# A change to a kernel

A Trainium2 kernel in raw Bass. Each change is traced through the code before it is run; then its result is given, and at the end why.

## The inputs

From the reference program:

~~~python
D_MODEL = 1024
BATCH = 1
SEQ = 256
DEPTH = 2
HEAD_DIM = 64
ROT_DIM = HEAD_DIM // 4
ROPE_THETA = 500000.0
EPS = 1e-6
Q_BLOCK = 128
A_HEADS = 4
IDX_HEADS = 8
IDX_DIM = 64
INDEX_TOPK = 256
B_HEADS = 4
MOBA_BLOCK = 256
MOBA_TOPK = 3
MOBA_Q_CHUNK = 16
C_HEADS = 4
C_VDIM = 2 * HEAD_DIM
D_FF = 2816
WIDTH_A = A_HEADS * HEAD_DIM
WIDTH_B = B_HEADS * HEAD_DIM
WIDTH_C = C_HEADS * C_VDIM
MIX_WIDTH = WIDTH_A + WIDTH_B + WIDTH_C
IN_SPLITS = (A_HEADS * HEAD_DIM, HEAD_DIM, HEAD_DIM, IDX_HEADS * IDX_DIM, IDX_DIM, IDX_HEADS,
             B_HEADS * HEAD_DIM, B_HEADS * HEAD_DIM, B_HEADS * HEAD_DIM,
             C_HEADS * 2 * HEAD_DIM, C_HEADS * 2 * HEAD_DIM, C_HEADS * C_VDIM,
             D_MODEL, D_MODEL, D_MODEL)
IN_WIDTH = sum(IN_SPLITS)
SSD_EXPAND = 2
SSD_D_INNER = SSD_EXPAND * D_MODEL
SSD_HEAD_DIM = 64
SSD_HEADS = SSD_D_INNER // SSD_HEAD_DIM
SSD_GROUPS = 4
SSD_HPG = SSD_HEADS // SSD_GROUPS
SSD_STATE = 128
SSD_CONV = 4
SSD_CHUNK = 128
def setup_inputs(seed=0):
    out = dict(first_inputs(seed))
    for name, value in second_inputs(seed + 1).items():
        if name != "x":
            out[name + "_2"] = value
    return out
def setup_inputs(seed=0):
    import zlib
    import numpy as np
    out = dict(_drawn_inputs(seed))
    spreads = {}
    factors = {'diff_subln_g': 3.215,
     'ln_ffn1_2': 5.673,
     'ln_mix_2': 3.231,
     'conv_b_2': 4.037,
     'ssd_norm_2': 19.364,
     'q_lora_norm_2': 8.0,
     'kv_lora_norm_2': 8.0,
     'q_norm_2': 8.0,
     'k_norm_2': 8.0,
     'ln_ffn2_2': 6.806,
     'd_skip_2': 8.0}
    for name, (base, spread) in spreads.items():
        noise = np.random.default_rng([zlib.crc32(name.encode()), seed]).standard_normal(out[name].shape)
        drawn = base * np.exp(spread * noise) if base else spread * noise
        out[name] = __import__('jax').numpy.asarray(drawn.astype(out[name].dtype))
    for name, factor in factors.items():
        out[name] = (out[name] * factor).astype(out[name].dtype)
    return out
~~~

## The kernel

This version passes the check below. Parts that the changes do not touch are left out, as marked.

~~~python
import concourse.bass as bass
from concourse import mybir
import numpy as np
import contextlib
F32 = mybir.dt.float32
F32R = mybir.dt.float32r
I32 = mybir.dt.int32
ALU = mybir.AluOpType
ACT = mybir.ActivationFunctionType
AX = mybir.AxisListType
T, DM, DF = 256, 1024, 2816
NP = DF // 256
NS, NR = 3, 3
# ... lines 14 to 19 left out
CUT = {0: 4, 1: 2}
# ... lines 21 to 37 stand in the diff
for _l in range(2):
    PHASES += [("ffn", _l, 2), ("mix2", _l, 0), ("ffn", _l, 3)]
# ... lines 40 to 52 left out
    def then_inc(self, sem, n):
        return self
class Lane:
# ... lines 56 to 59 left out
    def done(self, *name):
        self.n += 1
        if name:
            assert self.eng is not None or name not in self.names, name
            self.names[name] = self.n
        return self.sem, 1
    def also(self, *name):
        self.names[name] = self.n
    def last(self):
        return self.sem, self.n
    def wait_ge(self, sem, n):
        if self.held.get(id(sem), 0) < n:
            self.held[id(sem)] = n
            if self.eng is not None:
                self.eng.wait_ge(sem, n)
    def matmul(self, o, l, r, start, stop):
        return self.eng.matmul(o, l, r, start=start, stop=stop) if self.eng else Said()
    def transpose(self, o, v, ident):
        return self.eng.transpose(o, v, ident) if self.eng else Said()
    def activation(self, o, v, f, **kw):
        return self.eng.activation(o, v, f, **kw) if self.eng else Said()
    def tensor_tensor(self, o, a, b, op):
        return self.eng.tensor_tensor(o, a, b, op) if self.eng else Said()
    def tensor_scalar(self, o, a, s1, s2, op0, op1=None):
# ... lines 84 to 86 left out
    def stt(self, o, a, s, b, op0, op1):
        return self.eng.scalar_tensor_tensor(out=o, in0=a, scalar=s, in1=b, op0=op0, op1=op1) if self.eng else Said()
# ... lines 89 to 99 left out
    def max(self, o, v):
        return self.eng.max(o, v) if self.eng else Said()
    def match_replace(self, o, m, v, x):
        return self.eng.match_replace(o, m, v, x) if self.eng else Said()
    def dma_start(self, o, v):
        return self.eng.dma_start(o, v) if self.eng else Said()
class Task:
    def __init__(self, what, key, banks=(), bufs=()):
        self.what, self.key, self.banks, self.bufs = what, key, banks, bufs
class Steps:
    def __init__(self, n):
        self.before, self.after = [[] for _ in range(n)], [[] for _ in range(n)]
        self.asked = []
# ... lines 113 to 120 stand in the diff
                t.banks = tuple((n + i) % 4 for i in range(m))
                n += m
        return self
# ... lines 124 to 128 left out
FT_AT = (23, 1)
# ... lines 130 to 138 stand in the diff
    add(2, 1, "qi")
    add(3, 1, "tr", ("qi", 0), 1)
    add(3, 1, "tr", ("qi", 2), 1)
# ... lines 142 to 161 left out
    for kind, x, s, nm, tn, av in HEADS1:
        k = 1 if kind == "c" else 2
        pt = tuple((m + i) % 3 for i in range(k))
        before = [key for key, _ in had][-2:-1]
        last = [key for key, own in had if set(own) & set(pt)][-1:]
# ... lines 167 to 178 left out
    for h in range(4):
# ... lines 180 to 186 stand in the diff
    add(2, 0, "ev", "cq")
# ... lines 188 to 202 left out
    at = {}
    for s, (kind, j) in enumerate(mix2_tiles()):
# ... lines 205 to 251 left out
    for kind, j in MIX2:
# ... lines 253 to 256 left out
    last, n, out = {b: -1 for b in range(4, 8)}, 0, {}
    order = [("cq", 0), ("dkv", 0)]
    for kind, j in MIX2:
        order += [(kind, 2 * j), (kind, 2 * j + 1)] if kind == "ukv" else [(kind, j)]
    for key in order:
        if key[0] in ("xbc", "z"):
# ... lines 263 to 271 left out
def build(nc, I, consts, out, phases=PHASES):
# ... lines 273 to 276 left out
    def sb(name, shape, dt, off=None):
        size = (int(np.prod(shape[1:])) * mybir.dt.size(dt) + 31) // 32 * 32
        if off is None:
            off = where[0]
            where[0] += size
        return nc.alloc_sbuf_tensor_at(name, shape, dt, offset=1152 + off)
    PE, SC, VE, GP, SP = (Lane(sem(n)) for n in ("pe_done", "act_done", "dve_done", "pool_done", "sp_done"))
    known = {}
    def at(*name):
        return known[name] if known else (PE.sem, 1)
    ST = sb("ST", [128, NS, 2048], F32)
    WH = sb("WH", [128, NR, 2048], F32R)
    WL = sb("WL", [128, NR, 2048], F32R)
    XHL = sb("XHL", [128, 8, 2, T], F32R)
    XH, XL = XHL[:, :, 0, :], XHL[:, :, 1, :]
    X = sb("X", [128, 2, DM], F32)
    R2 = where[0]
    RH = sb("RH", [128, 16, T], F32R)
    RL = sb("RL", [128, 16, T], F32R)
    C = sb("C", [128, NCONST], F32)
    GC = sb("GC", [128, 4, 128], F32)
    RBC = sb("RBC", [128, T], F32)
    SM = sb("SM", [128, 320], F32)
# ... lines 300 to 302 left out
    ARENA = where[0]
    PS = ctx.enter_context(nc.psum_tensor("PS", [128, 8, 512], F32))
    def ar(name, shape, off, dt=F32):
        return sb(name, shape, dt, ARENA + off)
# ... lines 307 to 311 left out
    SS, SD, RR, RH2 = SM[:, 0:2], SM[:, 2:4], SM[:, 4:6], SM[:, 6:8]
    EPSC, HALFPI, SUBG, LE, GKQ = SM[:, 8:9], SM[:, 9:10], SM[:, 10:12], SM[:, 12:16], SM[:, 16:18]
    col = [18]
# ... lines 315 to 327 stand in the diff
    SQ = ar("SQ", [128, 2, 512], 32768)
    T1, T2 = ar("T1", [128, 2, 8, 16], 36864), ar("T2", [128, 2, 8, 16], 37888)
    QTA, KTA = ar("QTA", [128, 2, T], 38912), ar("KTA", [128, 1, T], 40960)
    QTB, KTB = ar("QTB", [128, 2, T], 41984), ar("KTB", [128, 2, T], 44032)
# ... lines 332 to 374 left out
    QKS, QKD, RQK, NRQ = small(32), small(32), small(32), small(16)
    SSM, RSC = small(2), small(2)
    assert col[0] <= 320
    plan, T0 = [], []
# ... lines 379 to 390 left out
        for what, i in FFN:
# ... lines 392 to 422 left out
        for kind, j in MIX2:
# ... lines 424 to 442 left out
    for kind, l, j in phases:
        T0.append(len(plan))
        if kind == "ffn":
            plan_ffn(l, j)
        elif kind == "mix1":
            plan_mix1(l)
# ... lines 449 to 457 stand in the diff
    s_st = [sem(f"st{i}_landed") for i in range(NS)]
    s_cut = {i: [sem(f"tile{i}_part{j}_landed") for j in range(n)] for i, n in CUT.items()}
    s_gain, s_x = sem("gains_landed"), [sem("x0_landed"), sem("x1_landed")]
    s_ident, s_const, s_out = sem("ident_landed"), sem("const_landed"), sem("out_stored")
# ... lines 462 to 464 left out
    landed, rounds = {}, [0] * NS
# ... lines 466 to 484 left out
    for gi, g in enumerate(groups):
# ... lines 486 to 490 left out
    NCONSTS = 16 * (1 + sum(len(g) for g in groups[1:]) + 8)
    def gcol(name, i=0):
        gi, r = rows[name]
        return GC[:, gi, r + i:r + i + 1]
    def gain(p, k):
        kind, l, j = phases[p]
# ... lines 497 to 504 left out
    OUT0 = {"mix1": 29, "mix2": 50}
# ... lines 506 to 508 left out
    TURNS = {"qi": (0, 0, 4, QTI), "ki": (1, 384, 1, KTI), "qa": (1, 0, 2, QTA), "ka": (1, 256, 1, KTA),
             "qb": (0, 0, 2, QTB), "kb": (0, 256, 2, KTB), "qc": (1, 0, 4, QTC), "kc": (0, 0, 4, KTC)}
    HEADS = {"misc": (1, 5, ((0, 4, 0), (4, 1, 1))), "qkb": (0, 8, ((0, 4, 2), (4, 4, 3))), "qc": (1, 8, ((0, 8, 4),)),
             "kc": (0, 8, ((0, 8, 5),))}
    GO = {"ffn": 33, "mix1": 33, "mix2": 54}
    def of(t):
        return slice(t * 128, (t + 1) * 128)
    def half(n):
        return slice(n * 512, (n + 1) * 512)
# ... lines 518 to 522 left out
    def x_left(p, own, h):
# ... lines 524 to 530 stand in the diff
            if b in freed:
                PE.wait_ge(*at(*freed[b]))
    def turn_x(e, p, own, h):
        src = X if not own else MG if phases[p][0] == "mix1" else M1
        for k in range(4 * h, 4 * h + 4):
            b = XBANKS[own][k]
            clear(b)
            for t in range(2):
                if own:
                    e.wait_ge(*at("m", p, t, k // 4))
                else:
                    x_ready(e, p, t, k // 4)
                m = e.transpose(PS[:, b, of(t)], src[:, t, k * 128:(k + 1) * 128], ident)
            m.then_inc(*e.done("xt", p, own, k))
            freed[b] = ("xl", p, own, k)
    def turn_gains(e, gi, b):
        clear(b)
        n = nrows[gi]
        e.transpose(PS[:, b, 0:n], ROWS[0:n, gi, :], ident[0:n, 0:n]).then_inc(*e.done("gt", gi))
        freed[b] = ("gc", gi)
    def r_row(e, p, b):
        clear(b)
        e.wait_ge(*at("rr", p))
        for t in range(2):
# ... lines 555 to 560 stand in the diff
            wh, wl = view(WH, tile), view(WL, tile)
# ... lines 562 to 589 stand in the diff
                if s == 0 and k == 3:
                    turn_x(e, p, "", 1)
                if tile in CUT:
                    e.wait_ge(*at("lo", tile, k * CUT[tile] // 8))
# ... lines 594 to 603 left out
    def wide(e, tile, hi, lo, ks, banks, first, last, cols, off=0):
        wh, wl = view(WH, tile), view(WL, tile)
# ... lines 606 to 612 left out
    def first_tile(e, p, banks, cols):
        for k in range(4):
# ... lines 615 to 617 left out
            wh, wl = view(WH, T0[p]), view(WL, T0[p])
# ... lines 619 to 624 left out
    def square_out(e, p, s):
        j = s - OUT0[phases[p][0]]
        h, n = j // 2, j % 2
        tile, banks = T0[p] + s, OBANKS[j % 2]
        wh, wl = view(WH, tile), view(WL, tile)
# ... lines 630 to 649 left out
    def tensor_qk(e, b, hh, qT, kT):
        r = slice(64 * hh, 64 * hh + 64)
        e.matmul(PS[:, b, 0:128], qT[r, 0:128], kT[r, 0:128], True, True)
        return e.matmul(PS[:, b, 128:384], qT[r, 128:256], kT[r, 0:256], True, True)
    def tensor_task1(e, p, w):
# ... lines 655 to 664 stand in the diff
            for c in range(c0, min(c0 + 2, n)):
# ... lines 666 to 668 left out
            m.then_inc(*e.done("tr", p, name, c0))
# ... lines 670 to 725 left out
            e.wait_ge(*at("lo", tile))
# ... lines 727 to 783 left out
        what, key, banks = w.what, w.key, w.banks
# ... lines 785 to 923 left out
            e.wait_ge(*at("lo", tile))
# ... lines 925 to 996 left out
    def tensor_program(e):
# ... lines 998 to 1002 left out
        for p, (kind, l, j) in enumerate(phases):
            if kind == "ffn":
                tensor_ffn(e, p)
            elif kind == "mix1":
# ... lines 1007 to 1009 left out
# ... lines 1010 to 1020 stand in the diff
        e.activation(WH[:, i, j * m:(j + 1) * m], ST[:, i, j * m:(j + 1) * m], ACT.Copy).then_inc(*e.done("hi", i, j))
    def gains_at(p):
        kind, l, j = phases[p]
        return rows["norm_g" if kind == "mix1" or kind == "ffn" and j < 2 else
                    "ln_mix" if kind == "mix2" else ("ln_ffn1", "ln_ffn2")[j - 2]][0]
    def split_x_hi(e, p, own, h):
# ... lines 1027 to 1030 left out
        for k in range(4 * h, 4 * h + 4):
            e.wait_ge(*at("xt", p, own, k))
            e.activation(XH[:, k, :], PS[:, XBANKS[own][k], 0:256], ACT.Copy,
                         scale=0.5 if own else gain(p, k)).then_inc(*e.done("xh", p, own, k))
    def rms(e, p):
        for t in range(2):
# ... lines 1037 to 1039 left out
            e.activation(JK[:, :], X[:, t, :], ACT.Square, accum_out=SS[:, t:t + 1]).then_inc(*e.done())
        e.wait_ge(*e.last())
        e.activation(SD, SS, ACT.Sqrt, bias=EPSC, scale=1.0 / DM).then_inc(*e.done("sd", p))
    def scalar_tables(e):
        e.wait_ge(*at("le"))
        e.activation(LE, LE, ACT.Exp).then_inc(*e.done("lexp"))
        for blk, (RC, RS, nf) in enumerate(((RC1, RS1, 8), (RC2, RS2, 32))):
# ... lines 1047 to 1078 stand in the diff
                    split_x_hi(e, p + 1, "", 0)
            else:
                weights_hi(e, t0 + s + 2)
# ... lines 1082 to 1093 stand in the diff
        if j == 0:
            split_x_hi(e, p, "o", 1)
        if j == 3 and p + 1 < len(phases):
            split_x_hi(e, p + 1, "", 0)
    def scalar_task1(e, p, w):
        what, key, banks = w.what, w.key, w.banks
# ... lines 1100 to 1114 left out
        elif what == "gate":
# ... lines 1116 to 1118 left out
            for t in range(2):
                e.activation(G3[:, key // 2, t, half(key % 2)], PS[:, b + t, :], ACT.Tanh,
                             scale=RH2[:, t:t + 1]).then_inc(*e.done("ev", p, key, t))
# ... lines 1122 to 1203 left out
        what, key, banks = w.what, w.key, w.banks
# ... lines 1205 to 1323 left out
        elif what in ("gate2", "gate1"):
# ... lines 1325 to 1384 left out
    def scalar_program(e):
# ... lines 1386 to 1391 left out
        for p, (kind, l, j) in enumerate(phases):
            if kind == "ffn":
                scalar_ffn(e, p)
            elif kind == "mix1":
                scalar_mix1(e, p)
            else:
                scalar_mix2(e, p)
# ... lines 1399 to 1407 stand in the diff
        c = slice(j * m, (j + 1) * m)
        e.wait_ge(*at("hi", i, j))
# ... lines 1410 to 1418 stand in the diff
            e.stt(XL[:, k, :], PS[:, XBANKS[own][k], 0:256], 0.5 if own else gain(p, k), XH[:, k, :].bitcast(F32),
                  ALU.mult, ALU.subtract).then_inc(*e.done("xl", p, own, k))
    def rms_end(e, p):
# ... lines 1422 to 1425 left out
        e.tensor_scalar(RH2, RR, 0.5, None, ALU.mult).then_inc(*e.done("rh2", p))
# ... lines 1427 to 1429 left out
        e.tensor_copy(RBC[:, :], PS[:, b, 0:256]).then_inc(*e.done("rbc", p))
    def gains_end(e, gi, b):
        e.wait_ge(*at("gt", gi))
        e.tensor_copy(GC[:, gi, 0:nrows[gi]], PS[:, b, 0:nrows[gi]]).then_inc(*e.done("gc", gi))
# ... lines 1434 to 1455 left out
    def vector_tables_end(e):
        e.wait_ge(*at("lexp"))
        for l in range(2):
            e.tensor_tensor(LNEG[:, l:l + 1], LE[:, 2 * l + 1:2 * l + 2], LE[:, 2 * l:2 * l + 1],
                            ALU.subtract).then_inc(*e.done())
        e.wait_ge(*e.last())
        for l in range(2):
            e.tensor_scalar(LNEG[:, l:l + 1], LNEG[:, l:l + 1], float(LAM0[l]), None, ALU.subtract).then_inc(*e.done("lam", l))
        for blk, (RC, RS, nf) in enumerate(((RC1, RS1, 8), (RC2, RS2, 32))):
            e.wait_ge(*at("cos", blk))
            e.tensor_scalar(RS[:, :, 0:nf], RS[:, :, nf:2 * nf], -1.0, None, ALU.mult).then_inc(*e.done())
# ... lines 1467 to 1526 stand in the diff
        h4 = U[u][:, :, 0:nh * 64].rearrange("p t (h d) -> p t h d", d=64)
        e.wait_ge(*at("hr", p, key))
        e.tensor_tensor(h4, h4, HR[:, 0:2 * nh].rearrange("p (t h) -> p t h", t=2).unsqueeze(3).to_broadcast([128, 2, nh, 64]),
                        ALU.mult).then_inc(*e.done("hmul", p, key))
        e.wait_ge(s_const, NCONSTS)
# ... lines 1532 to 1536 left out
    def rope1(e, p, u, h0, n):
# ... lines 1538 to 1540 left out
        e.wait_ge(*at("rope_tables", 0))
# ... lines 1542 to 1546 left out
        e.tensor_tensor(h4, a, b, ALU.add).then_inc(*e.done())
# ... lines 1548 to 1556 stand in the diff
                e.tensor_scalar(GC[:, 1 + i, 0:120], GC[:, 1 + i, 0:120], 0.5, None, ALU.mult).then_inc(*e.done())
                e.tensor_scalar(SUBG[:, i:i + 1], gcol("subln", i), float(1.0 - LAM0[i]), None, ALU.mult).then_inc(*e.done())
            e.also("gains")
        elif what == "ev":
            j, name = key
            b, cols = (4, 6)[j % 2] + 1, M1COLS[name]
            e.wait_ge(*at("tile", T0[p] + (1, 3, 5, 6, 8, 10, 12)[j]))
# ... lines 1564 to 1660 left out
        elif what == "ft":
            c = 4 + key
            e.wait_ge(*at("oh", p, c))
            e.stt(RL[:, c, :], PS[:, banks[0], 0:256], SUBG[:, l:l + 1], RH[:, c, :].bitcast(F32), ALU.mult,
                  ALU.subtract).then_inc(*e.done("ol", p, c))
# ... lines 1666 to 1676 stand in the diff
            residual(e, p, 0, 1, 2)
# ... lines 1678 to 1684 stand in the diff
                vector_tail(e, p, s)
                continue
            for w in MIX1S.before[s]:
                vector_task1(e, p, w)
            if s == 0:
# ... lines 1690 to 1696 stand in the diff
# ... lines 1697 to 1752 left out
        what, key, banks = w.what, w.key, w.banks
# ... lines 1754 to 1961 left out
    def vector_mix2(e, p):
        for s in range(54):
# ... lines 1964 to 1973 left out
            if s == 0:
# ... lines 1975 to 1981 stand in the diff
                vector_task2(e, p, w)
            if s in (45, 49):
                n = (s - 45) // 4
                for t in range(2):
                    v = G1[:, t, half(n)]
                    e.wait_ge(*at("tile", T0[p] + s))
                    e.wait_ge(*at("gate1", p, n, t))
                    e.stt(v, v, 1.0, PS[:, 4 + 2 * n + t, :], ALU.add, ALU.mult).then_inc(*e.done("g", p, t, n))
# ... lines 1990 to 1992 left out
    def vector_program(e):
# ... lines 1994 to 2000 left out
        for p, (kind, l, j) in enumerate(phases):
            if kind == "ffn":
                vector_ffn(e, p)
            elif kind == "mix1":
# ... lines 2005 to 2013 stand in the diff
            e.wait_ge(*at("ev", p, "qi", 1))
            rope1(e, p, 0, 0, 8)
            e.also("rope", p, "qi")
# ... lines 2017 to 2023 left out
        elif what == "hm":
            u, nh, _ = HEADS[key]
# ... lines 2026 to 2037 left out
    def pool_mix1(e, p):
        for s in range(33):
# ... lines 2040 to 2046 stand in the diff
            if s == 26:
                for n in range(2):
                    for t in range(2):
                        e.wait_ge(*at("g", p, 1, t, n))
                        e.tensor_tensor(MG[:, t, half(n)], MG[:, t, half(n)], G3[:, 1, t, half(n)],
                                        ALU.add).then_inc(*e.done("m1", p, t, n))
    def pool_task2(e, p, w):
        what, key = w.what, w.key
# ... lines 2055 to 2103 left out
        elif what == "gated":
# ... lines 2105 to 2111 left out
                e.tensor_tensor(SQS[:, :, :], SQS[:, :, :], SQT[:, :, :], ALU.add).then_inc(*e.done("sqs", p, key))
# ... lines 2113 to 2133 stand in the diff
                pool_mix2(e, p)
    def load_tile(e, i):
        k, cols, pieces = plan[i]
# ... lines 2137 to 2142 stand in the diff
    def load_part(e, i, j):
        k, cols, pieces = plan[i]
# ... lines 2145 to 2158 left out
        for gi in range(1, 4):
# ... lines 2160 to 2163 left out
        l, what = j // 4, j % 4
# ... lines 2165 to 2194 left out
    def sync_program(e):
# ... lines 2196 to 2205 left out
        for i in range(NS, NT):
            load_tile(e, i)
            for j in range(2 * (i - NS), 2 * (i - NS) + 2):
                if j < NCONSTS // 16:
# ... lines 2210 to 2225 stand in the diff
        lane.begin(None)
        program(lane)
    for lane, _ in programs:
        known.update({name: (lane.sem, n) for name, n in lane.names.items()})
    with ctx:
        with nc.Block() as block:
            @block.sync
            def _(e):
# ... lines 2234 to 2236 left out
            def _(e):
# ... lines 2238 to 2240 left out
            def _(e):
# ... lines 2242 to 2244 left out
            def _(e):
# ... lines 2246 to 2248 left out
            def _(e):
# ... lines 2250 to 2274 left out
~~~

## The check

Each version is built for the chip and then run in the instruction-level simulator with its race detector on. The run must end, and the outputs must be finite and agree with the reference within bounds. A version can fail by a data race, a semaphore race, a deadlock, NaN or inf, wrong values, a read of memory that it has not written, or a refusal by the build. The simulator fills memory that was never written with NaN and refuses most reads of bytes that still belong to an earlier tile.

## Change 1, to the kernel above

~~~diff
--- before.py
+++ after.py
@@ -21,17 +21,18 @@
 PIECES = {"ident": (0, 128), "cmask": (128, 384), "tri": (512, 128), "sel": (640, 32), "inv1": (672, 8),
           "inv2": (680, 32), "ones": (712, 128)}
 NCONST = 840
-FFN = [("g", 0), ("u", 0), ("g", 1), ("u", 1)]
-for _i in range(2, NP):
-    FFN += [("g", _i), ("u", _i), ("d", _i - 2)]
-FFN += [("d", NP - 2), ("d", NP - 1)]
+FFN = [(_w, _i) for _i in range(NP) for _w in ("g", "u")] + [("d", _i) for _i in range(NP)]
 UP_AT = {i: FFN.index(("u", i)) for i in range(NP)}
 GATE_AT = {i: FFN.index(("g", i)) for i in range(NP)}
+DOWN = 2 * NP
+HIDDEN_AT = [max(UP_AT[i] + 1, 3) for i in range(NP - 1)] + [UP_AT[NP - 1] + 2]
+PRODUCTS = (("m1", 0, "q", 1, 0), ("m2", 2, "q", 3, 1), ("m3", 6, "q", 2, 3), ("m6", 5, "t", 2, 6), ("m5", 3, "t", 0, 4),
+            ("m7", 4, "t", 1, 5), ("m4", 1, "t", 3, 2))
+MBANK = {_n: _b for _n, _, _, _, _b in PRODUCTS}
 MIX2 = [("xbc", 0), ("uq", 0), ("gate2", 0), ("uq", 1), ("uq", 2), ("ukv", 0), ("uq", 3), ("ukv", 1), ("xbc", 1),
         ("xbc", 2), ("gate2", 1), ("xbc", 3), ("xbc", 4), ("xbc", 5), ("xbc", 6), ("xbc", 7), ("xbc", 8), ("xbc", 9),
         ("xbc", 10), ("xbc", 11), ("mla", 0), ("mla", 1), ("z", 0), ("z", 1), ("z", 2), ("gate1", 0), ("z", 3),
         ("gate1", 1), ("z", 4), ("z", 5), ("z", 6), ("z", 7)]
-FFN_POOL, MIX1_POOL, MIX2_POOL = (), (), ()
 PHASES = []
 for _l in range(2):
     PHASES += [("ffn", _l, 0), ("mix1", _l, 0), ("ffn", _l, 1)]
@@ -113,8 +114,7 @@
     def add(self, step, where, what, key=None, nbanks=0, bufs=()):
         t = Task(what, key, nbanks, bufs)
         (self.before if where == 0 else self.after)[step].append(t)
-    def close(self):
-        n = 0
+    def close(self, n=0):
         for s in range(len(self.before)):
             for t in self.before[s] + self.after[s]:
                 m = t.banks
@@ -130,9 +130,6 @@
 def mix1_steps():
     S = Steps(33)
     add = S.add
-    add(0, 0, "setup", 1, 1)
-    add(0, 1, "setup", 2, 1)
-    add(1, 0, "setup", 3, 1)
     add(1, 1, "gains")
     for j, (s, name) in enumerate(((2, "qi"), (4, "misc"), (6, "qkb"), (7, "vb"), (9, "qc"), (11, "kc"), (13, "vc"))):
         add(s, 0, "ev", (j, name))
@@ -180,7 +177,7 @@
         add(*FT_AT, "ft", h, 1)
     for j in range(6):
         add(15 + 2 * j, 0, "gate", j)
-    return S.close()
+    return S.close(3)
 def mix2_steps():
     S = Steps(54)
     add = S.add
@@ -315,13 +312,20 @@
     def small(n):
         col[0] += n
         return SM[:, col[0] - n:col[0]]
-    ROWS, LP, LQ = ar("ROWS", [128, 4, 128], 0), ar("LP", [128, 2, 4, 64], 20480), ar("LQ", [128, 4, 64], 24576)
-    POS, POF = ar("POS", [128, 4], 28672, I32), ar("POF", [128, 4], 28704)
-    ANG = [ar("ANG0", [128, 3, 2, 8], 28736), ar("ANG1", [128, 3, 2, 32], 28992)]
-    GS, US = ar("GS", [128, 2, 2, T], 2048), ar("US", [128, 2, 2, T], 2048 + 4096)
-    GB, UB = ar("GB", [128, 2, T], 32768), ar("UB", [128, 2, T], 32768 + 2048)
-    HB = RH[:, :, :].rearrange("p (a b) t -> p a b t", b=2)
-    HL = RL[:, :, :].rearrange("p (a b) t -> p a b t", b=2)
+    ROWS, LP, LQ = ar("ROWS", [128, 4, 128], 0), ar("LP", [128, 2, 4, 64], 8192), ar("LQ", [128, 4, 64], 10240)
+    POS, POF = ar("POS", [128, 4], 11264, I32), ar("POF", [128, 4], 11296)
+    ANG = [ar("ANG0", [128, 3, 2, 8], 11328), ar("ANG1", [128, 3, 2, 32], 11520)]
+    GS = [ar(f"GS{i}", [128, 2, T], a)[:, :, :] for i, a in enumerate((79872, 18432))]
+    EB = ar("EB", [128, 2, T], 81920)
+    HPLACE = [R2 + 3584 * (8 - i) if i < 9 else ARENA + 32768 + 3584 * (10 - i) for i in range(NP)]
+    H8 = [sb(f"H8_{i}", [128, 1024], F32, a)[:, :] for i, a in enumerate(HPLACE)]
+    HL = [sb(f"HL{i}", [128, 1024], F32R, a)[:, 128:] for i, a in enumerate(HPLACE)]
+    HH = [ar(f"HH{i}", [128, 896], 40448 + 3584 * i, F32R)[:, :] for i in range(NP)]
+    TS = [ar(f"TS{i}", [128, 2048], 8192 * i)[:, :] for i in range(3)]
+    TL = [ar(f"TL{i}", [128, 2048], 8192 * i, F32R)[:, :] for i in range(3)]
+    TH = [ar("TH0", [128, 2048], 24576, F32R)[:, :]]
+    TH += [XHL[:, 4 * i:4 * i + 4].rearrange("p k a t -> p (k a t)") for i in range(2)]
+    UM = TS[2][:, 0:512]
     G3 = ar("G3", [128, 3, 2, DM], 0)
     U = [ar("U0", [128, 2, 512], 24576)[:, :, :], ar("U1", [128, 2, 512], 28672)[:, :, :]]
     MG = ar("MG", [128, 2, DM], 24576)
@@ -449,9 +453,7 @@
         else:
             plan_mix2(l)
     NT = len(plan)
-    POOLED = set()
-    for p, (kind, l, j) in enumerate(phases):
-        POOLED |= {T0[p] + s for s in {"ffn": FFN_POOL, "mix1": MIX1_POOL, "mix2": MIX2_POOL}[kind]}
+    SUMMED = {T0[p] + DOWN + i: (p, i) for p, (kind, _, _) in enumerate(phases) if kind == "ffn" for i in range(NP)}
     def view(W, i):
         k, cols, _ = plan[i]
         return W[:, i % NR, 0:k * cols].rearrange("p (k c) -> p k c", c=cols)
@@ -524,7 +526,7 @@
         if own:
             return T0[p] + {"mix1": 24, "mix2": 41}[phases[p][0]]
         kind = phases[p - 1][0]
-        return T0[p - 1] + (UP_AT[NP - 1] if kind == "ffn" else OUT0[kind] + 1 + 2 * h)
+        return T0[p - 1] + (DOWN + NP - 1 if kind == "ffn" else OUT0[kind] + 1 + 2 * h)
     freed = {}
     def clear(*banks):
         for b in banks:
@@ -555,6 +557,21 @@
             m = e.matmul(PS[:, b, of(t)], RR[:, t:t + 1].to_broadcast([128, 128]), ident, True, True)
         m.then_inc(*e.done("rrow", p))
         freed[b] = ("rbc", p)
+    def tensor_product(e, p, i, name, a, kind, c, b):
+        tile = T0[p] + DOWN + i
+        c = slice(c * 512, (c + 1) * 512)
+        if kind == "q":
+            wh, wl = WH[:, tile % NR, c], WL[:, tile % NR, c]
+        else:
+            wh, wl = TH[i % 3][:, c], TL[i % 3][:, c]
+            e.wait_ge(*at("tl", p, i))
+        e.wait_ge(*at("hl", p, i))
+        if i == 0:
+            clear(b)
+        fh, fl = HH[i][:, of(a)], HL[i][:, of(a)]
+        e.matmul(PS[:, b, :], fh, wh, i == 0, False)
+        e.matmul(PS[:, b, :], fh, wl, False, False)
+        return e.matmul(PS[:, b, :], fl, wh, False, i == NP - 1)
     def tensor_ffn(e, p):
         for s, (what, i) in enumerate(FFN):
             tile = T0[p] + s
@@ -562,28 +579,28 @@
             if tile not in CUT:
                 e.wait_ge(*at("lo", tile))
             if what == "d":
-                last = i == NP - 1
-                e.wait_ge(*at("hl", p, i))
-                for n in range(2):
-                    for t in range(2):
-                        b = 2 * n + t
-                        if i == 0:
-                            clear(b)
-                        for k in range(2):
-                            fh, fl = HB[:, i % 4, k, of(t)], HL[:, i % 4, k, of(t)]
-                            e.matmul(PS[:, b, :], fh, wh[:, k, half(n)], i == 0 and k == 0, False)
-                            e.matmul(PS[:, b, :], fh, wl[:, k, half(n)], False, False)
-                            m = e.matmul(PS[:, b, :], fl, wh[:, k, half(n)], False, last and k == 1)
-                        if last:
-                            m.then_inc(*e.done("o", p, t, n))
-                            freed[b] = ("x", p, t, n)
-                        elif n * t:
-                            m.then_inc(*e.done("tile", tile))
-                        if last and n == 1 and t == 0 and p + 1 < len(phases):
-                            turn_x(e, p + 1, "", 0)
-                if last:
-                    e.also("tile", tile)
+                if i < NP - 2:
+                    for name, a, kind, c, b in PRODUCTS:
+                        m = tensor_product(e, p, i, name, a, kind, c, b)
+                    m.then_inc(*e.done("tile", tile))
+                elif i == NP - 2:
+                    e.wait_ge(*at("lo", tile + 1))
+                    for name, a, kind, c, b in PRODUCTS:
+                        for j in (i, i + 1):
+                            m = tensor_product(e, p, j, name, a, kind, c, b)
+                        m.then_inc(*e.done(name, p))
+                        if name == "m3":
+                            e.also("tile", tile)
+                            e.also("tile", tile + 1)
+                    freed.update({0: ("um", p), 1: ("x", p, 1, 1), 2: ("x", p, 0, 1), 3: ("x3", p), 4: ("x", p, 1, 0),
+                                  5: ("x7", p), 6: ("um", p)})
+                    if p + 1 < len(phases):
+                        turn_x(e, p + 1, "", 0)
                 continue
+            if p == 0 and s == 18:
+                e.wait_ge(s_const, NCONSTS)
+                for gi in range(1, 4):
+                    turn_gains(e, gi, gi - 1)
             b = 4 + 2 * (what == "u")
             clear(b, b + 1)
             for k in range(8):
@@ -655,10 +672,7 @@
         what, key, banks = w.what, w.key, w.banks
         first = p == 1
         clear(*banks)
-        if what == "setup" and first:
-            e.wait_ge(s_const, NCONSTS)
-            turn_gains(e, key, banks[0])
-        elif what == "tr":
+        if what == "tr":
             name, c0 = key
             u, a, n, _ = TURNS[name]
             e.wait_ge(*at("rope", p, name))
@@ -1010,11 +1024,11 @@
     def weights_hi(e, i):
         if i >= NT:
             return
-        n = plan[i][0] * plan[i][1]
+        a, n = 512 if i in SUMMED else 0, plan[i][0] * plan[i][1]
         if i >= NR:
             e.wait_ge(*at("tile", i - NR))
         e.wait_ge(*landed[i])
-        e.activation(WH[:, i % NR, 0:n], ST[:, i % NS, 0:n], ACT.Copy).then_inc(*e.done("hi", i))
+        e.activation(WH[:, i % NR, a:n], ST[:, i % NS, a:n], ACT.Copy).then_inc(*e.done("hi", i))
     def weights_hi_part(e, i, j):
         m = plan[i][0] * plan[i][1] // CUT[i]
         e.wait_ge(s_cut[i][j], 16)
@@ -1047,32 +1061,43 @@
             e.wait_ge(*at("angle", blk))
             e.activation(RS[:, :, nf:2 * nf], ANG[blk][:, 0], ACT.Sin).then_inc(*e.done("sin", blk))
             e.activation(RC[:, :, 0:nf], ANG[blk][:, 2], ACT.Sin, scale=-1.0, bias=HALFPI).then_inc(*e.done("cos", blk))
+    def sums_hi(e, p, i):
+        e.wait_ge(*at("ts", p, i))
+        if i in (1, 2):
+            e.wait_ge(*at("tile", T0[p] + UP_AT[NP - 1]))
+        elif i > 2:
+            e.wait_ge(*at("tile", T0[p] + DOWN + i - 3))
+        e.activation(TH[i % 3], TS[i % 3], ACT.Copy).then_inc(*e.done("th", p, i))
+    def hidden_hi(e, p, i):
+        e.wait_ge(*at("s4", p, i))
+        e.activation(HH[i], H8[i][:, 128:], ACT.Copy).then_inc(*e.done("hh", p, i))
     def scalar_ffn(e, p):
         t0 = T0[p]
         for s in range(len(FFN)):
             for i in range(NP):
-                if s == max(UP_AT[i] + 2, 4):
-                    e.wait_ge(*at("m", p, i))
-                    if i >= 4:
-                        e.wait_ge(*at("tile", t0 + FFN.index(("d", i - 4))))
-                    e.activation(HB[:, i % 4], US[:, i % 2], ACT.Copy).then_inc(*e.done("hh", p, i))
-            for i in range(NP):
                 if s == UP_AT[i] + 1:
                     e.wait_ge(*at("tile", t0 + UP_AT[i]))
-                    if i:
-                        e.wait_ge(*at("us", p, i - 1))
-                    e.activation(UB[:, :, :], PS[:, 6:8, 256:512], ACT.Copy).then_inc(*e.done("ub", p, i))
+                    e.wait_ge(*at("gs", p, i))
+                    e.activation(EB[:, :, :], PS[:, 6:8, 256:512], ACT.Copy).then_inc(*e.done("ub", p, i))
                 if s == GATE_AT[i] + 1:
                     e.wait_ge(*at("tile", t0 + GATE_AT[i]))
                     if i:
-                        e.wait_ge(*at("gs", p, i - 1))
-                    e.activation(GB[:, :, :], PS[:, 4:6, 256:512], ACT.Copy).then_inc(*e.done("gb", p, i))
+                        e.wait_ge(*at("us", p, i - 1))
+                    e.activation(EB[:, :, :], PS[:, 4:6, 256:512], ACT.Copy).then_inc(*e.done("gb", p, i))
             if s == 0 and p == 0:
                 split_x_hi(e, p, "", 1)
                 for j in range(CUT[1]):
                     weights_hi_part(e, 1, j)
                 weights_hi(e, 2)
                 rms(e, p)
+            elif s == DOWN:
+                sums_hi(e, p, 1)
+                weights_hi(e, t0 + s + 2)
+            elif s == len(FFN) - 2:
+                weights_hi(e, t0 + s + 2)
+                e.wait_ge(*at("m1", p))
+                e.wait_ge(*at("tile", t0 + DOWN + NP - 3))
+                e.activation(UM, PS[:, MBANK["m1"], :], ACT.Copy, scale=0.5).then_inc(*e.done("uv", p))
             elif s == len(FFN) - 1:
                 weights_hi(e, t0 + s + 2)
                 if p + 1 < len(phases):
@@ -1082,12 +1107,18 @@
                 if s == 0:
                     split_x_hi(e, p, "", 1)
                     rms(e, p)
-            if p == 0 and s == 24:
+            if s == DOWN - 2:
+                sums_hi(e, p, 0)
+            if p == 0 and s == 17:
                 scalar_tables(e)
             for i in range(NP):
                 if s == max(UP_AT[i] + 1, 3):
                     e.wait_ge(*at("gg", p, i))
-                    e.activation(GS[:, i % 2], GS[:, i % 2], ACT.Silu).then_inc(*e.done("silu", p, i))
+                    e.activation(GS[i % 2], GS[i % 2], ACT.Silu).then_inc(*e.done("silu", p, i))
+                if s == HIDDEN_AT[i] + 2:
+                    hidden_hi(e, p, i)
+            if DOWN <= s < len(FFN) - 2:
+                sums_hi(e, p, s + 2 - DOWN)
     def scalar_tail(e, p, s):
         j = s - OUT0[phases[p][0]]
         weights_hi(e, T0[p] + s + 2)
@@ -1399,9 +1430,9 @@
     def weights_lo(e, i):
         if i >= NT:
             return
-        n = plan[i][0] * plan[i][1]
+        a, n = 512 if i in SUMMED else 0, plan[i][0] * plan[i][1]
         e.wait_ge(*at("hi", i))
-        e.tensor_tensor(WL[:, i % NR, 0:n], ST[:, i % NS, 0:n], WH[:, i % NR, 0:n].bitcast(F32),
+        e.tensor_tensor(WL[:, i % NR, a:n], ST[:, i % NS, a:n], WH[:, i % NR, a:n].bitcast(F32),
                         ALU.subtract).then_inc(*e.done("lo", i))
     def weights_lo_part(e, i, j):
         m = plan[i][0] * plan[i][1] // CUT[i]
@@ -1410,9 +1441,6 @@
         e.tensor_tensor(WL[:, i, c], ST[:, i, c], WH[:, i, c].bitcast(F32), ALU.subtract).then_inc(*e.done("lo", i, j))
         if j == CUT[i] - 1:
             e.also("lo", i)
-    def vector_lo(e, i):
-        if i not in POOLED:
-            weights_lo(e, i)
     def split_x_lo(e, p, own, h):
         for k in range(4 * h, 4 * h + 4):
             e.wait_ge(*at("xh", p, own, k))
@@ -1467,60 +1495,90 @@
             e.tensor_copy(RC[:, :, nf:2 * nf], RC[:, :, 0:nf]).then_inc(*e.done("rope_tables", blk))
     def residual(e, p, t, n, b):
         e.wait_ge(*at("o", p, t, n))
-        if phases[p][0] == "ffn":
-            e.stt(X[:, t, half(n)], PS[:, b, :], RH2[:, t:t + 1], X[:, t, half(n)], ALU.mult,
-                  ALU.add).then_inc(*e.done("x", p, t, n))
-        else:
-            e.tensor_tensor(X[:, t, half(n)], PS[:, b, :], X[:, t, half(n)], ALU.add).then_inc(*e.done("x", p, t, n))
+        e.tensor_tensor(X[:, t, half(n)], PS[:, b, :], X[:, t, half(n)], ALU.add).then_inc(*e.done("x", p, t, n))
+    def sums_lo(e, p, i):
+        e.wait_ge(*at("th", p, i))
+        e.tensor_tensor(TL[i % 3], TS[i % 3], TH[i % 3].bitcast(F32), ALU.subtract).then_inc(*e.done("tl", p, i))
+    def hidden_lo(e, p, i):
+        e.wait_ge(*at("hh", p, i))
+        e.tensor_tensor(HL[i], H8[i][:, 128:], HH[i].bitcast(F32), ALU.subtract).then_inc(*e.done("hl", p, i))
+    def add_product(e, p, name, t, n, f, *done):
+        e.wait_ge(*at(name, p))
+        x = X[:, t, half(n)]
+        e.stt(x, PS[:, MBANK[name], :], f, x, ALU.mult, ALU.add).then_inc(*e.done(*done))
+    def add_um(e, p, t, n):
+        x = X[:, t, half(n)]
+        e.tensor_tensor(x, x, UM, ALU.add).then_inc(*e.done("xu", p, t, n))
     def vector_ffn(e, p):
         t0 = T0[p]
         for s in range(len(FFN)):
-            if s == len(FFN) - 1:
-                residual(e, p, 0, 0, 0)
-                residual(e, p, 1, 0, 1)
-                residual(e, p, 0, 1, 2)
-                if p + 1 < len(phases):
-                    split_x_lo(e, p + 1, "", 0)
-                residual(e, p, 1, 1, 3)
-                vector_lo(e, t0 + s + 2)
-                continue
             for i in range(NP):
-                if s == max(UP_AT[i] + 2, 4):
-                    e.wait_ge(*at("hh", p, i))
-                    e.tensor_tensor(HL[:, i % 4], US[:, i % 2], HB[:, i % 4].bitcast(F32),
-                                    ALU.subtract).then_inc(*e.done("hl", p, i))
-            for i in range(NP):
-                if s == max(UP_AT[i] + 1, 3):
-                    e.wait_ge(*e.last())
-                    e.tensor_tensor(GS[:, i % 2], GS[:, i % 2], RBC[:, :].unsqueeze(1).to_broadcast([128, 2, T]),
-                                    ALU.mult).then_inc(*e.done("gg", p, i))
                 if s == UP_AT[i] + 1:
                     e.wait_ge(*at("ub", p, i))
-                    e.wait_ge(*e.last())
-                    e.tensor_tensor(US[:, i % 2], PS[:, 6:8, 0:256], UB[:, :, :], ALU.add).then_inc(*e.done("us", p, i))
+                    e.tensor_tensor(H8[i][:, 0:512], PS[:, 6:8, 0:256], EB[:, :, :], ALU.add).then_inc(*e.done("us", p, i))
+                if s == max(UP_AT[i] + 1, 3):
+                    e.wait_ge(*at("rbc", p))
+                    e.wait_ge(*at("gs", p, i))
+                    e.tensor_tensor(GS[i % 2], GS[i % 2], RBC[:, :].unsqueeze(1).to_broadcast([128, 2, T]),
+                                    ALU.mult).then_inc(*e.done("gg", p, i))
                 if s == GATE_AT[i] + 1:
                     e.wait_ge(*at("gb", p, i))
                     e.wait_ge(*e.last())
-                    e.tensor_tensor(GS[:, i % 2], PS[:, 4:6, 0:256], GB[:, :, :], ALU.add).then_inc(*e.done("gs", p, i))
+                    e.tensor_tensor(GS[i % 2], PS[:, 4:6, 0:256], EB[:, :, :], ALU.add).then_inc(*e.done("gs", p, i))
             if s == 0:
                 split_x_lo(e, p, "", 1)
             if s == 0 and p == 0:
                 for j in range(CUT[1]):
                     weights_lo_part(e, 1, j)
-            vector_lo(e, t0 + s + 2)
+            if s == DOWN:
+                sums_lo(e, p, 1)
+            if s < len(FFN) - 1:
+                weights_lo(e, t0 + s + 2)
+            if s == DOWN - 2:
+                sums_lo(e, p, 0)
             if s == 1:
                 rms_end(e, p)
             if s == 2:
                 row_end(e, p, 3)
             for i in range(NP):
-                if s == max(UP_AT[i] + 1, 3):
+                if s == HIDDEN_AT[i]:
                     e.wait_ge(*at("silu", p, i))
-                    e.wait_ge(*e.last())
-                    e.tensor_tensor(US[:, i % 2], GS[:, i % 2], US[:, i % 2], ALU.mult).then_inc(*e.done("m", p, i))
-            if p == 0 and s == 22:
+                    e.wait_ge(*at("un", p, i))
+                    e.tensor_tensor(H8[i][:, 0:512], GS[i % 2], H8[i][:, 0:512], ALU.mult).then_inc(*e.done("m", p, i))
+                if s == HIDDEN_AT[i] + 2:
+                    hidden_lo(e, p, i)
+            if DOWN <= s < len(FFN) - 2:
+                sums_lo(e, p, s + 2 - DOWN)
+            if p == 0 and s == 16:
                 vector_tables(e)
-            if p == 0 and s == 26:
+            if p == 0 and s == 18:
+                for gi in range(1, 4):
+                    gains_end(e, gi, gi - 1)
                 vector_tables_end(e)
+            if s == len(FFN) - 1:
+                e.wait_ge(*at("uv", p))
+                add_um(e, p, 1, 1)
+                e.wait_ge(*e.last())
+                add_product(e, p, "m2", 1, 1, 0.5, "x", p, 1, 1)
+                add_product(e, p, "m3", 1, 0, 0.5, "x3", p)
+                e.wait_ge(*at("m6", p))
+                e.stt(UM, PS[:, MBANK["m6"], :], 0.5, UM, ALU.mult, ALU.add).then_inc(*e.done("um", p))
+                e.wait_ge(*e.last())
+                add_um(e, p, 1, 0)
+                add_um(e, p, 0, 0)
+                e.wait_ge(*at("xu", p, 1, 0))
+                add_product(e, p, "m5", 1, 0, -0.5, "x", p, 1, 0)
+                e.wait_ge(*at("xu", p, 0, 0))
+                add_product(e, p, "m5", 0, 0, -0.5, "x5", p)
+                e.wait_ge(*e.last())
+                add_product(e, p, "m7", 0, 0, 0.5, "x", p, 0, 0)
+                e.wait_ge(*at("xu", p, 0, 1))
+                add_product(e, p, "m7", 0, 1, 0.5, "x7", p)
+                if p + 1 < len(phases):
+                    split_x_lo(e, p + 1, "", 0)
+                e.wait_ge(*at("x7", p))
+                add_product(e, p, "m4", 0, 1, -0.5, "x", p, 0, 1)
+                weights_lo(e, t0 + s + 2)
     def head_muls(e, p, key):
         u, nh, gains = HEADS[key]
         l = phases[p][1]
@@ -1548,9 +1606,7 @@
     def vector_task1(e, p, w):
         what, key, banks = w.what, w.key, w.banks
         l = phases[p][1]
-        if what == "setup" and p == 1:
-            gains_end(e, key, banks[0])
-        elif what == "gains" and p == 1:
+        if what == "gains" and p == 1:
             e.wait_ge(*e.last())
             for i in range(2):
                 e.tensor_tensor(GKQ[:, i:i + 1], GC[:, 1 + i, 126:127], GC[:, 1 + i, 127:128], ALU.mult).then_inc(*e.done())
@@ -1666,11 +1722,11 @@
     def vector_tail(e, p, s):
         j = s - OUT0[phases[p][0]]
         if j < 2:
-            vector_lo(e, T0[p] + s + 2)
+            weights_lo(e, T0[p] + s + 2)
             if j == 0:
                 split_x_lo(e, p, "o", 1)
         elif j == 2:
-            vector_lo(e, T0[p] + s + 2)
+            weights_lo(e, T0[p] + s + 2)
             residual(e, p, 0, 0, 4)
             residual(e, p, 1, 0, 5)
         else:
@@ -1678,7 +1734,7 @@
             if p + 1 < len(phases):
                 split_x_lo(e, p + 1, "", 0)
             residual(e, p, 1, 1, 3)
-            vector_lo(e, T0[p] + s + 2)
+            weights_lo(e, T0[p] + s + 2)
     def vector_mix1(e, p):
         for s in range(33):
             if s >= 29:
@@ -1690,7 +1746,7 @@
                 split_x_lo(e, p, "", 1)
             if s == 28:
                 split_x_lo(e, p, "o", 0)
-            vector_lo(e, T0[p] + s + 2)
+            weights_lo(e, T0[p] + s + 2)
             if s == 1:
                 rms_end(e, p)
             for w in MIX1S.after[s]:
@@ -1975,7 +2031,7 @@
                 split_x_lo(e, p, "", 1)
             if s == 47:
                 split_x_lo(e, p, "o", 0)
-            vector_lo(e, T0[p] + s + 2)
+            weights_lo(e, T0[p] + s + 2)
             if s == 1:
                 rms_end(e, p)
             for w in MIX2S.after[s]:
@@ -2005,9 +2061,6 @@
                 vector_mix1(e, p)
             else:
                 vector_mix2(e, p)
-    def pool_lo(e, i):
-        if i in POOLED:
-            weights_lo(e, i)
     def pool_task1(e, p, w):
         what, key = w.what, w.key
         if what == "qi":
@@ -2040,7 +2093,6 @@
             for w in MIX1S.before[s]:
                 if w.what != "hm":
                     pool_task1(e, p, w)
-            pool_lo(e, T0[p] + s + 2)
             for w in MIX1S.before[s] + MIX1S.after[s]:
                 if w.what == "hm" or w in MIX1S.after[s]:
                     pool_task1(e, p, w)
@@ -2113,21 +2165,69 @@
             else:
                 e.also("sqs", p, key)
     def pool_mix2(e, p):
-        e.wait_ge(*at("x", p - 1, 1, 1))
+        e.wait_ge(*at("x", p - 1, 0, 1))
         for q in range(2):
             e.memset(CB[:, q, :, 0:3], 0.0).then_inc(*e.done())
         e.also("pad", p)
         for s in range(54):
             for w in MIX2S.before[s]:
                 pool_task2(e, p, w)
-            pool_lo(e, T0[p] + s + 2)
             for w in MIX2S.after[s]:
                 pool_task2(e, p, w)
+    def pool_ffn(e, p):
+        t0 = T0[p]
+        for s in range(len(FFN)):
+            for i in range(NP - 1):
+                if s == HIDDEN_AT[i]:
+                    scale_up(e, p, i)
+                if s == HIDDEN_AT[i] + 1:
+                    pair_sums(e, p, i)
+            if DOWN - 2 <= s < len(FFN) - 2:
+                tile_sums(e, p, s + 2 - DOWN)
+            if s == DOWN:
+                scale_up(e, p, NP - 1)
+            if s == HIDDEN_AT[NP - 1]:
+                pair_sums(e, p, NP - 1)
+        e.wait_ge(*at("um", p))
+        add_um(e, p, 0, 1)
+    def scale_up(e, p, i):
+        h = H8[i][:, 0:512].rearrange("p (k t) -> p k t", k=2)
+        e.wait_ge(*at("us", p, i))
+        e.wait_ge(*at("rbc", p))
+        e.tensor_tensor(h, h, RBC[:, :].unsqueeze(1).to_broadcast([128, 2, T]), ALU.mult).then_inc(*e.done("un", p, i))
+    def pair_sums(e, p, i):
+        a21, a11, a22, a12, s1, s3, s2, s4 = (H8[i][:, of(j)] for j in range(8))
+        e.wait_ge(*at("m", p, i))
+        e.tensor_tensor(s1, a21, a22, ALU.add).then_inc(*e.done("s1", p, i))
+        e.tensor_tensor(s3, a11, a21, ALU.subtract).then_inc(*e.done())
+        e.wait_ge(*at("s1", p, i))
+        e.tensor_tensor(s2, s1, a11, ALU.subtract).then_inc(*e.done("s2", p, i))
+        e.wait_ge(*at("s2", p, i))
+        e.tensor_tensor(s4, a12, s2, ALU.subtract).then_inc(*e.done("s4", p, i))
+    def tile_sums(e, p, i):
+        tile = T0[p] + DOWN + i
+        q = [ST[:, tile % NS, j * 512:(j + 1) * 512] for j in range(4)]
+        t1, t2, t4 = TS[i % 3][:, 0:512], TS[i % 3][:, 1024:1536], TS[i % 3][:, 1536:2048]
+        e.wait_ge(*landed[tile])
+        if i > 2:
+            e.wait_ge(*at("tile", tile - 3))
+        elif i == 2:
+            e.wait_ge(*at("m", p, NP - 2))
+        elif p == 0:
+            e.wait_ge(*at("gt", 3))
+            e.wait_ge(*at("cos", 1))
+            e.wait_ge(*at("rope_tables", 1))
+        e.tensor_tensor(TS[i % 3][:, 0:1024].rearrange("p (a c) -> p a c", a=2),
+                        ST[:, tile % NS, 512:1536].rearrange("p (a c) -> p a c", a=2),
+                        q[0].unsqueeze(1).to_broadcast([128, 2, 512]), ALU.subtract).then_inc(*e.done("t1", p, i))
+        e.wait_ge(*at("t1", p, i))
+        e.tensor_tensor(t2, q[2], t1, ALU.add).then_inc(*e.done("t2", p, i))
+        e.wait_ge(*at("t2", p, i))
+        e.tensor_tensor(t4, t2, q[3], ALU.subtract).then_inc(*e.done("ts", p, i))
     def pool_program(e):
         for p, (kind, l, j) in enumerate(phases):
             if kind == "ffn":
-                for s in range(len(FFN)):
-                    pool_lo(e, T0[p] + s + 2)
+                pool_ffn(e, p)
             elif kind == "mix1":
                 pool_mix1(e, p)
             else:
@@ -2137,6 +2237,8 @@
         o = ST[:, i % NS, 0:k * cols].rearrange("p (k c) -> p k c", c=cols)
         if i >= NS:
             e.wait_ge(*at("lo", i - NS))
+            if i - NS in SUMMED:
+                e.wait_ge(*at("ts", *SUMMED[i - NS]))
         for w, c0 in pieces:
             n = w.shape[1]
             e.dma_start(o[:, :, c0:c0 + n], w.rearrange("(k p) c -> p k c", p=128)).then_inc(s_st[i % NS], 16)
@@ -2210,16 +2312,15 @@
                     load_const(e, j)
             for p, (kind, l, _) in enumerate(phases):
                 if kind == "mix2" and i == T0[p] + 4:
-                    e.wait_ge(*at("x", p - 1, 1, 1))
+                    e.wait_ge(*at("x", p - 1, 0, 1))
                     load_params(e, l)
                 for n in range(8):
                     if kind == "mix2" and i == T0[p] + (30, 30, 35, 35, 36, 37, 40, 42)[n]:
                         load_decay(e, p, l, n)
         p = len(phases) - 1
-        for n in range(2):
-            for t in range(2):
-                e.wait_ge(*at("x", p, t, n))
-                e.dma_start(out[0, of(t), half(n)], X[:, t, half(n)]).then_inc(s_out, 16)
+        for t, n in ((1, 1), (1, 0), (0, 0), (0, 1)):
+            e.wait_ge(*at("x", p, t, n))
+            e.dma_start(out[0, of(t), half(n)], X[:, t, half(n)]).then_inc(s_out, 16)
         e.wait_ge(s_out, 64)
     programs = ((SP, sync_program), (SC, scalar_program), (VE, vector_program), (GP, pool_program), (PE, tensor_program))
     for lane, program in programs:
~~~

### Trace

1. Hunks in order.
   - `FFN` puts 22 gate/up tiles first, then 11 down tiles (`DOWN`=22, NP=11). `PRODUCTS` names seven products on banks 0-6.
   - `close(3)` replaces three `setup` tasks.
   - The arena is re-laid: ROWS/LP/POS/ANG, GS, EB, H8/HL/HH, TS/TL/TH, UM.
   - `SUMMED` replaces `POOLED`, and `x_left` changes.
   - PE: `tensor_product`, and gains turned at s=18.
   - ACT: `sums_hi`, `hidden_hi`, `UM`. Splits of down tiles skip 512 columns.
   - DVE: `sums_lo`, `hidden_lo`, a new residual chain. Tables move to s=16 and 18.
   - Pool: `pool_ffn`. SP: `load_tile` also waits on `ts`; stores are reordered.

2. Algebra. H8 blocks are (k0,t0),(k0,t1),(k1,t0),(k1,t1), named a21,a11,a22,a12, so row 1 is t1 and column 1 is k0. Pool forms s1=a21+a22, s3=a11-a21, s2=s1-a11, s4=a12-s2. HH drops block 0, so indices 0..6 are a11,a22,a12,s1,s3,s2,s4. Weight quarters: B11=q1, B12=q0, B21=q3, B22=q2. `tile_sums` gives q1-q0=-T1, q2-q0=T3, q2+t1=T2, t2-q3=T4.

3. The products are then m1=a11·B11, m2=a12·B21, m3=s4·B22, m6=s2·T2, m5=-s1·T1, m7=s3·T3, m4=a22·T4.
   - (1,1)=m1+m2.
   - (1,0)=m1+m6+M5+m3, with m5 taken at -0.5.
   - (0,0)=m1+m6+M5+m7.
   - (0,1)=m1+m6+m7-m4.

   These are the Winograd sums. Is the dropped `RH2` lost? `scale_up` multiplies the up half by RBC and every product carries 0.5, so r/2 is restored.

4. H8 overlap. Places step by 3584 bytes but H8 is 4096 long, so s4 of i lies on a21 of i-1, except for i=9, which is placed apart from H8[8]. Could s4(i) destroy a live a21? Its last readers are s1 and s3 of i-1, earlier on Pool, and s4(i) waits on `s2`, a later Pool count. HL begins 512 bytes in and is untouched. H8[0] ends at R2+32768, which is the end of RH+RL (16384 each). H8[10] is at 32768, H8[9] at 36352 and ends at 40448, where HH0 starts. HH ends at 79872 (GS0), then EB runs 81920 to 83968.

5. In-place lows. `HL[i] = H8[128:] - HH` and `TL = TS - TH` write the elements they read, aligned one to one. `hh` waits on `s4`, so all Pool reads and writes, s3 included, are done.

6. GS1 (18432) and UM (16384) lie in TS2. `tile_sums(2)` waits on `at("m", p, NP - 2)`, the last reader of GS1; m(10) uses GS0. ACT writes UM after `tile` DOWN+8; tile i=8 is the last TS2 user (9 uses TS0, 10 uses TS1). Closed.

7. GS/EB reuse. gs(2) at s=5 overwrites GS0 after m(0) at s=3, covered by `e.last()`. ub(i) waits on `gs`(i) and gb(i) on `us`(i-1), so EB is free each time.

8. TH1/TH2 are halves of XHL. sums_hi(1) and (2) wait on tile `UP_AT[10]`, the last gate/up reader. The name `tile` DOWN+10 is given at m3, while TH1 is still read by m6,m5,m7,m4 of j=10. Could the next phase overwrite XHL early? `split_x_hi` waits on `xt`, whose transposes follow m4 on PE. The Trainium skill says matmuls start and complete in program order. Closed. WH/WL are read only by q products, finished at m3.

9. Skipped 512 columns. q0 appears in no "q" product (indices 1,3,2), so the unwritten part of WH/WL is unread.

10. Bank release. Bank 4 (m5) is freed by `("x", p, 1, 0)`, yet `x5` reads it afterwards. Can PE write it sooner? Before its first write PE runs `turn_x(p+1,"",0)`, whose transposes call `x_ready` on n=0. That body is left out, but t=0 concerns x(0,0), a later DVE count than x5. Bank 5 uses `x7`, its second reader. Bank 0 is read by ACT, and `um` follows a DVE wait on `uv`. At i=0 `clear` covers each bank for earlier users.

11. Bank 2 is freed by x(0,1), issued after `split_x_lo(p+1,"",0)`. If `turn_x` half 0 used bank 2, DVE, ACT and PE would form a cycle. `XBANKS` is left out. The old code turned while bank 3 was still accumulating, so half 0 avoids 3; nothing printed puts 2 in it. Not a finding.

12. Schedule at the seam.
   - DVE s=20 issues m(9). Pool s=22 runs tile_sums(2), then scale_up(10).
   - ACT s=22: ub(10), sums_hi(1), hi(24), silu(10), hidden_hi(9), sums_hi(2). DVE follows the same order.
   - Pool s=23: tile_sums(3) waits on down 0, which needs only lo(22), tl(0), hl(0) and free banks, all issued at s≤22. Then pair_sums(10); ACT takes it at s=25.
   - Middle, s=26: sums_hi(6) waits on down 3 and ts(6), and Pool's own wait is also down 3.
   - Last: s=30 makes sums 10 and lo(32). ACT s=31 does hi(33), needing down 8, then `uv`. PE's merged step needs lo(32), tl(10), hl(10), all earlier.

   No cycle among the printed lines. Tile 25's load waits on lo(22) and ts(0); the ST slot is protected from Pool.

13. Residual chain. DVE waits separate add_um from each following product on the same X block. x7 waits on Pool's xu(0,1), which needs only `um`. UM is rewritten after `add_um(1,1)`, covered by the earlier `e.last()`. pool_mix2 and SP now wait on x(0,1), the new last block.

14. Setup. ROWS lies in TS0, and LP, POS and ANG in TS1. For p=0, tile_sums(0) and (1) wait on `gt` 3, `cos` 1, `rope_tables` 1, after the last readers. Gains use banks 0-2, freed by `gc`. `close(3)` keeps the old bank rotation since three one-bank tasks went.

15. Constant loads. SP issues two per tile from i=3. PE at s=18 can rely on lo(20), so loads through tile 23, or 42 constants. If `vector_tables` at s=16 needs all of them, lo(18) gives tile 21, or 38. The group list and that wait are left out; this count cannot be closed. It is the chief deadlock risk.

16. Legality. Pool touches SBUF only; each `stt` and `tensor_tensor` has one PSUM input; matmul N is 512 in one bank.

17. Space in bytes. The fixed part printed is 1152+73728+16384+8192+32768+3360+2048+1024+1280=139936. With 83968 it reaches 223904 of 229376, plus three left-out lines of the fixed part. The mix buffers' old extent is left out too, and 16 KiB may be reserved, so whether this is growth cannot be formed.

18. Weighing. No printed line fails. The riskiest new access is bank 4 under the early `freed` name, closed by `turn_x` waiting on x(0,0) after x5. What remains lies in unseen lines: the constant count, `XBANKS`, the SBUF extent. The forecast is a pass, with deadlock the next most likely result.

Verdict before the run: it passes the check (chance of passing: 75 in 100).

### Result

The version passed the check.

## Why change 1 passed

A near version failed with a data race:

~~~text
RaceCondition: Single-core race (core 0)
READ(GS_73) without proper synchronization with prior op WRITE(GS_73) which is DVE instruction #27, but this READ is only synchronized with DVE instructions through #26.
Prior Instruction I-5014 : DVE TensorTensor wait:S[dve_done]>=26 out=[dt.float32@GS_73_set:[[512, 128], [1, 512]]] in=[dt.float32@PS_set+2048:[[4096, 128], [512, 2], [1, 256]], dt.float32@EB_74_set:[[512, 128], [1, 512]]] op=AluOpType.add  update:S[dve_done]++1
[cut]
~~~

From that version to this one (the hunks that bear on the fault; 2 others are left out):

~~~diff
--- before.py
+++ after.py
@@ -316,5 +316,6 @@
     POS, POF = ar("POS", [128, 4], 11264, I32), ar("POF", [128, 4], 11296)
     ANG = [ar("ANG0", [128, 3, 2, 8], 11328), ar("ANG1", [128, 3, 2, 32], 11520)]
-    GS, EB = ar("GS", [128, 2, T], 79872), ar("EB", [128, 2, T], 81920)
+    GS = [ar(f"GS{i}", [128, 2, T], a)[:, :, :] for i, a in enumerate((79872, 18432))]
+    EB = ar("EB", [128, 2, T], 81920)
     HPLACE = [R2 + 3584 * (8 - i) if i < 9 else ARENA + 32768 + 3584 * (10 - i) for i in range(NP)]
     H8 = [sb(f"H8_{i}", [128, 1024], F32, a)[:, :] for i, a in enumerate(HPLACE)]
@@ -1114,5 +1115,5 @@
                 if s == max(UP_AT[i] + 1, 3):
                     e.wait_ge(*at("gg", p, i))
-                    e.activation(GS[:, :, :], GS[:, :, :], ACT.Silu).then_inc(*e.done("silu", p, i))
+                    e.activation(GS[i % 2], GS[i % 2], ACT.Silu).then_inc(*e.done("silu", p, i))
                 if s == HIDDEN_AT[i] + 2:
                     hidden_hi(e, p, i)
@@ -1519,10 +1520,10 @@
                     e.wait_ge(*at("rbc", p))
                     e.wait_ge(*at("gs", p, i))
-                    e.tensor_tensor(GS[:, :, :], GS[:, :, :], RBC[:, :].unsqueeze(1).to_broadcast([128, 2, T]),
+                    e.tensor_tensor(GS[i % 2], GS[i % 2], RBC[:, :].unsqueeze(1).to_broadcast([128, 2, T]),
                                     ALU.mult).then_inc(*e.done("gg", p, i))
                 if s == GATE_AT[i] + 1:
                     e.wait_ge(*at("gb", p, i))
                     e.wait_ge(*e.last())
-                    e.tensor_tensor(GS[:, :, :], PS[:, 4:6, 0:256], EB[:, :, :], ALU.add).then_inc(*e.done("gs", p, i))
+                    e.tensor_tensor(GS[i % 2], PS[:, 4:6, 0:256], EB[:, :, :], ALU.add).then_inc(*e.done("gs", p, i))
             if s == 0:
                 split_x_lo(e, p, "", 1)
@@ -1546,5 +1545,5 @@
                     e.wait_ge(*at("silu", p, i))
                     e.wait_ge(*at("un", p, i))
-                    e.tensor_tensor(H8[i][:, 0:512], GS[:, :, :], H8[i][:, 0:512], ALU.mult).then_inc(*e.done("m", p, i))
+                    e.tensor_tensor(H8[i][:, 0:512], GS[i % 2], H8[i][:, 0:512], ALU.mult).then_inc(*e.done("m", p, i))
                 if s == HIDDEN_AT[i] + 2:
                     hidden_lo(e, p, i)
@@ -2212,5 +2212,7 @@
         if i > 2:
             e.wait_ge(*at("tile", tile - 3))
-        elif p == 0 and i < 2:
+        elif i == 2:
+            e.wait_ge(*at("m", p, NP - 2))
+        elif p == 0:
             e.wait_ge(*at("gt", 3))
             e.wait_ge(*at("cos", 1))
~~~

The tightest place is s=3 of an FFN phase. Because of `max(UP_AT[i] + 1, 3)`, `gg` of i=0 is issued at s=3. In the same pass of DVE's loop, `GATE_AT[i] + 1` is 3 for i=1, so `gs`(1) is the next DVE instruction. ACT's Silu for i=0 waits only on `gg`(0), and `m`(0) comes later still.

With the near version's single `GS`, `gs`(1) could overwrite the gate before Silu read it. The message fits: DVE #27 is the add of PS at banks 4 and 5 and `EB` into `GS`, waiting for `dve_done` 26, which `e.last()` gives after `gg`(0). The reader, synchronized only through #26, is not printed; it is likely that Silu. Only i=0 collides: for i from 1 to 9, `gg`(i) and `m`(i) are at s=2i+2 and `gs`(i+1) at 2i+3.

Here `GS[i % 2]` sends `gs`(1) to the second buffer. The next write of buffer 0, `gs`(2) at s=5, follows `m`(0) under `e.last()`. The second buffer lies in TS2, so `tile_sums` of i=2 waits on `("m", p, NP - 2)`, the product of i=9 and last reader of buffer 1.

The rule is the race detector's: an access by another engine to the same bytes needs a semaphore wait covering the earlier write. It comes from the message; the code shows the missing wait.

On a chip. No chip run of this version is shown, and a pass in the simulator leaves that open.

The trace in hindsight. Steps 6 and 7 carry the forecast: they close the reuse of both `GS` buffers, though neither notes that `gs`(1) is issued at s=3 right after `gg`(0), where one buffer failed.

Step 12 is false in "silu(10), hidden_hi(9)": the loop over i issues `hidden_hi` of 9 before Silu of 10. Nothing hangs on that order. Step 16 is false in "each `stt` and `tensor_tensor` has one PSUM input": `add_um` and `hidden_lo` have none; the true bound is at most one.

Steps 10, 11, 15 and 17 rested on left-out lines (`x_ready`, `XBANKS`, the constant groups, the fixed space). The pass settles for this build and simulation that the banks do not deadlock, the constants arrive in time and the space suffices.

To carry over. When a software pipeline delays its first trip with a `max(...)`, list that step's instructions per engine: a buffer safe on every later trip may be rewritten there before another engine reads it. When the cure is a second buffer placed in borrowed space, find the wait that covers its last reader.
